# A change to a kernel

A Trainium2 kernel in raw Bass for eight cores. Each change is traced through the code before it is run; then its result is given, and at the end why.

## The inputs

From the reference program:

~~~python
D_MODEL = 2048
BATCH = 2
SEQ = 4096
DEPTH = 1
ROPE_THETA = 500000.0
EPS = 1e-6
A_GROUPS = 8
A_GROUP_DIM = 128
A_WIDTH = A_GROUPS * A_GROUP_DIM
CHUNK = 128
B_HEADS = 8
B_KV_HEADS = 2
B_HEAD_DIM = 128
B_WIDTH = B_HEADS * B_HEAD_DIM
IDX_HEADS = 16
IDX_DIM = 64
TOPK_MAX = 256
Q_BLOCK = 128
M_HEADS = 4
M_HEAD_DIM = 256
M_WIDTH = M_HEADS * M_HEAD_DIM
MEM_LEN = 256
SPLIT_SIZES = (
    A_WIDTH, A_WIDTH, A_WIDTH,
    B_WIDTH, B_KV_HEADS * B_HEAD_DIM, B_KV_HEADS * B_HEAD_DIM,
    B_WIDTH,
    IDX_HEADS * IDX_DIM, IDX_DIM, IDX_HEADS,
    M_WIDTH, M_WIDTH,
    D_MODEL, D_MODEL, D_MODEL,
)
D_IN = sum(SPLIT_SIZES)
SPLIT_OFFSETS = tuple(int(o) for o in np.cumsum(SPLIT_SIZES)[:-1])
def setup_inputs(seed: int = 0) -> dict:
    key = jax.random.key(seed)
    ks = jax.random.split(key, 24)
    f32 = jnp.float32
    nrm = lambda k, shape, scale: jax.random.normal(k, shape, f32) * scale
    L = DEPTH
    return {
        'x': jax.random.normal(ks[0], (BATCH, SEQ, D_MODEL), f32),
        'mem': jax.random.normal(ks[1], (BATCH, MEM_LEN, D_MODEL), f32),
        'positions': jnp.arange(SEQ, dtype=jnp.int32)[None, :]
                     + jax.random.randint(ks[2], (BATCH, 1), 0, 1024, dtype=jnp.int32),
        'norm_gain': 1.0 + nrm(ks[3], (L, D_MODEL), 0.01),
        'w_in': nrm(ks[4], (L, D_MODEL, D_IN), D_MODEL ** -0.5),
        'gmlp_ln_gain': 1.0 + nrm(ks[5], (L, A_WIDTH), 0.01),
        'gmlp_ln_bias': nrm(ks[6], (L, A_WIDTH), 0.01),
        'spatial_w': nrm(ks[7], (L, A_GROUPS, CHUNK, CHUNK), CHUNK ** -0.5),
        'spatial_b': 1.0 + nrm(ks[8], (L, A_GROUPS, CHUNK), 0.1),
        'w_branch_a': nrm(ks[9], (L, A_WIDTH, D_MODEL), A_WIDTH ** -0.5),
        'q_norm_gain': 1.0 + nrm(ks[10], (L, B_HEAD_DIM), 0.01),
        'k_norm_gain': 1.0 + nrm(ks[11], (L, B_HEAD_DIM), 0.01),
        'idx_k_ln_gain': 1.0 + nrm(ks[12], (L, IDX_DIM), 0.01),
        'idx_k_ln_bias': nrm(ks[13], (L, IDX_DIM), 0.01),
        'w_branch_b': nrm(ks[14], (L, B_WIDTH, D_MODEL), B_WIDTH ** -0.5),
        'mem_norm_gain': 1.0 + nrm(ks[15], (L, D_MODEL), 0.01),
        'w_mem_kv': nrm(ks[16], (L, D_MODEL, 2 * M_WIDTH), D_MODEL ** -0.5),
        'mem_q_norm_gain': 1.0 + nrm(ks[17], (L, M_HEAD_DIM), 0.01),
        'mem_k_norm_gain': 1.0 + nrm(ks[18], (L, M_HEAD_DIM), 0.01),
        'w_branch_m': nrm(ks[19], (L, M_WIDTH, D_MODEL), M_WIDTH ** -0.5),
        'w_out': nrm(ks[20], (L, D_MODEL, D_MODEL), D_MODEL ** -0.5),
    }
~~~

## The kernel

This version passes the check below. Parts that the changes do not touch are left out, as marked.

~~~python
import numpy as np
import concourse.bass as bass
import concourse.mybir as mybir
from concourse.bass_utils import run_bass_kernel_spmd
F32 = mybir.dt.float32
BF16 = mybir.dt.bfloat16
I32 = mybir.dt.int32
AF = mybir.ActivationFunctionType
ALU = mybir.AluOpType
AX = mybir.AxisListType
D = 2048
SEQ = 4096
NB = 8
NOWN = NB * 128
# ... lines 15 to 31 left out
class Signal:
    def __init__(self, nc, name, table, counted, step=1):
        self.sem = nc.alloc_semaphore(name)
        self.table = table
# ... lines 36 to 38 left out
    def mark(self, *event):
        self.n += self.step
        self.table[event] = self.n
        return self.sem
    def at(self, *event):
        return self.sem, self.table[event] if self.counted else self.table.get(event, 1)
class Banks:
# ... lines 46 to 50 left out
    def take(self, name, drained, bank=None):
        if bank is None:
            bank = self.i % self.n
            self.i += 1
        before, self.tenant[bank] = self.tenant[bank], drained
        self.where[name] = bank
        return bank, before
    def of(self, name):
        return self.where.get(name, 0)
class Mem:
# ... lines 61 to 63 left out
    def tile(self, name, free, dtype):
        free = list(free)
        size = int(np.prod(free)) * (2 if dtype == BF16 else 4)
        off = self.top
        self.top += (size + 31) // 32 * 32
        assert self.top <= SBUF_HI, f"{name}: {self.top} > {SBUF_HI}"
        t = self.nc.alloc_sbuf_tensor_at(name, [128, int(np.prod(free))], dtype, offset=off)
        ap = t[:, :]
        if len(free) == 2:
            ap = ap.rearrange("p (a b) -> p a b", a=free[0], b=free[1])
        elif len(free) == 3:
            ap = ap.rearrange("p (a b c) -> p a b c", a=free[0], b=free[1], c=free[2])
        return ap
class Prog:
    def __init__(self, nc, table, where, counted):
        self.nc = nc
        self.table = table
        self.counted = counted
        self.banks = Banks(where)
        self.PE = self.counter("pe_done")
        self.ACT = self.counter("act_done")
        self.DVE = self.counter("dve_done")
        self.POOL = self.counter("pool_done")
# ... lines 87 to 94 left out
        self.CM = self.counter("mask_in", 16)
# ... lines 96 to 100 left out
    def counter(self, name, step=1):
        return Signal(self.nc, name, self.table.setdefault(name, {}), self.counted, step)
    def declare(self):
        def di(name, shape, dt=F32):
            return self.nc.dram_tensor(name, list(shape), dt, kind="ExternalInput").ap()
# ... lines 106 to 125 left out
        self.y = self.nc.dram_tensor("y", [NOWN, D], F32, kind="ExternalOutput").ap()
    def plan(self):
        m = self.m = Mem(self.nc)
        self.psum = self.nc.alloc_psum_tensor("ps", [128, 8, 512], F32)
        self.ident = m.tile("ident", [128], BF16)
        self.ones = m.tile("ones", [128], BF16)
# ... lines 132 to 134 left out
        self.iwf = m.tile("iwf", [NB, 16], F32)
        self.cmnegb = m.tile("cmnegb", [512], BF16)
# ... lines 137 to 140 left out
        self.Vt = m.tile("Vt", [32, 256], BF16)
# ... lines 142 to 145 left out
        self.BT = m.tile("BT", [8, NOWN], BF16)
# ... lines 147 to 152 left out
        self.Sb = [m.tile("S0", [SEQ], F32)]
        b1e_top = m.top
        self.diag = [m.tile(f"diag{i}", [16, 128], BF16) for i in range(2)]
        self.negmT = m.tile("negmT", [32, 128], BF16)
        self.Sb.append(m.tile("S1", [SEQ], F32))
        m.top = b1e_top
        self.zb = [m.tile(f"zb{i}", [512], BF16) for i in range(4)]
        m.top = wbase
        self.relu = [m.tile(f"relu{i}", [512], BF16) for i in range(4)]
        self.Pb = [m.tile(f"P{i}", [512], BF16) for i in range(4)]
# ... lines 163 to 168 stand in the diff
        self.x = [m.tile(f"x{i}", [D], F32) for i in range(4)]
        assert m.top == s_top
        m.top = bt_top
        self.hTt = [m.tile(f"hTt{i}", [16, 128], BF16) for i in range(3)]
        self.kn = [m.tile(f"kn{i}", [4, 256], BF16) for i in range(2)]
        assert m.top == wbase
        m.top = s_top
        xs_top = m.top
        self.xs = [m.tile(f"xs{i}", [D], BF16) for i in range(3)]
        self.gain = m.tile("gain", [D], F32)
# ... lines 179 to 222 left out
        self.vln = m.tile("vln", [NB, 1024], BF16)
# ... lines 224 to 246 left out
    def bank(self, b):
        return self.psum[:, b, :]
    def bank_bf(self, b):
        return self.psum[:, b, :].bitcast(BF16)
# ... lines 251 to 255 left out
    def act_rows(self, e, site, bufs, t, dst, dst_free=None):
# ... lines 257 to 264 left out
        e.activation(out=sm[:, 1:2], in_=sm[:, 0:1], func=AF.Sqrt, bias=self.col(C_EPS), scale=1.0 / D).then_inc(self.ACT.mark(site, "sd", t), 1)
# ... lines 266 to 268 left out
        pb = self.bank_bf(self.banks.of((site, "tr", t, 0)))
        e.activation(out=dst[:, 0:8, :], in_=pb.rearrange("p (c t) -> p c t", c=8), func=AF.Copy).then_inc(self.ACT.mark(site, "hT", t), 1)
    def dve_rows(self, e, site, bufs, t, dst, dst_free=None):
        sm = bufs["small"][t % 4]
        e.wait_ge(*self.ACT.at(site, "sd", t))
        e.reciprocal(out=sm[:, 2:3], in_=sm[:, 1:2]).then_inc(self.DVE.mark(site, "rstd", t), 1)
# ... lines 275 to 278 left out
        e.scalar_tensor_tensor(out=bufs["xs"][t % 2], in0=bufs["x"][t % 2], scalar=sm[:, 2:3], in1=bufs["g"], op0=ALU.mult, op1=ALU.mult).then_inc(self.DVE.mark(site, "xs", t), 1)
# ... lines 280 to 282 left out
        pb = self.bank_bf(self.banks.of((site, "tr", t, 1)))
        e.tensor_copy(out=dst[:, 8:16, :], in_=pb.rearrange("p (c t) -> p c t", c=8)).then_inc(self.DVE.mark(site, "hT", t), 1)
    def pe_rows(self, e, site, bufs, t):
        e.wait_ge(*self.DVE.at(site, "xs", t))
        for half in range(2):
# ... lines 288 to 290 left out
            pb = self.bank_bf(b)
# ... lines 292 to 295 left out
    def pe_proj(self, e, name, drained, lhs, rhs, n=512, kc=16):
        b, before = self.banks.take(name, drained)
# ... lines 298 to 307 left out
    def pool_const(self, e):
        e.memset(self.identf, 0.0).then_inc(self.POOL.mark("const", 0), 1)
        e.wait_ge(*self.POOL.at("const", 0))
        e.affine_select(out=self.identf, in_=self.identf, pattern=[[-1, 128]], compare_op=ALU.not_equal, fill=1.0, base=0, channel_multiplier=1).then_inc(self.POOL.mark("const", 1), 1)
    def sp_const(self, e):
        e.dma_start(out=self.rows, in_=self.rows_d).then_inc(self.CONST.mark("rows"), 16)
        e.dma_start(out=self.cols, in_=self.cols_d).then_inc(self.CONST.mark("cols"), 16)
        e.dma_start(out=self.pow2, in_=self.pow2_d).then_inc(self.CONST.mark("all"), 16)
    def dve_const(self, e):
        e.memset(self.ones, 1.0).then_inc(self.DVE.mark("const", 0), 1)
        e.wait_ge(*self.POOL.at("const", 1))
        e.tensor_copy(out=self.ident, in_=self.identf).then_inc(self.DVE.mark("const", "all"), 1)
# ... lines 320 to 340 left out
    def pe_tr(self, e, t):
        e.wait_ge(*self.DVE.at("k", "xs", t))
        for half in range(2):
# ... lines 344 to 346 left out
            pb = self.bank_bf(b)
# ... lines 348 to 367 left out
    def pe_ktr(self, e, g):
        b, before = self.banks.take(("k", "ktr", g), (self.DVE, "k", "kT", g))
# ... lines 370 to 372 left out
        pb = self.bank_bf(b)
# ... lines 374 to 377 left out
        b, before = self.banks.take(("k", "itr", g), (self.ACT, "k", "ikT", g))
# ... lines 379 to 381 left out
        pb = self.bank_bf(b)
# ... lines 383 to 394 left out
    def act_hT(self, e, t):
# ... lines 396 to 399 left out
        pb = self.bank_bf(self.banks.of(("k", "tr", t, 0)))
# ... lines 401 to 420 left out
    def act_ikT(self, e, g):
        e.wait_ge(*self.PE.at("k", "itr", g))
        pb = self.bank_bf(self.banks.of(("k", "itr", g)))
# ... lines 424 to 471 left out
        e.reciprocal(out=sm[:, 2:3], in_=sm[:, 1:2]).then_inc(self.DVE.mark("k", "rstd", t), 1)
# ... lines 473 to 476 left out
    def dve_hT(self, e, t):
# ... lines 478 to 481 left out
        pb = self.bank_bf(self.banks.of(("k", "tr", t, 1)))
# ... lines 483 to 492 left out
    def dve_keys(self, e, t):
# ... lines 494 to 497 left out
        e.reciprocal(out=ks[:, 5:8], in_=ks[:, 5:8]).then_inc(self.DVE.mark("k", "krs", t), 1)
        e.wait_ge(*self.DVE.at("k", "krs", t))
        if tt == 0 and g >= 2:
            e.wait_ge(*self.PE.at("k", "ktr", g - 2))
            e.wait_ge(*self.POOL.at("k", "ikd", g - 2))
        for h in range(2):
            e.scalar_tensor_tensor(out=self.kn[g % 2][:, tt, h * 128:(h + 1) * 128], in0=ps[:, h * 128:(h + 1) * 128], scalar=ks[:, 6 + h:7 + h], in1=self.row(R_GK), op0=ALU.mult, op1=ALU.mult).then_inc(self.DVE.mark("k", "kn", t, h), 1)
        e.tensor_scalar(out=self.ikc[g % 2][:, tt, :], in0=ps[:, 256:320], scalar1=ks[:, 0:1], scalar2=ks[:, 5:6], op0=ALU.subtract, op1=ALU.mult).then_inc(self.DVE.mark("k", "ikn", t), 1)
    def dve_kT(self, e, g):
        e.wait_ge(*self.PE.at("k", "ktr", g))
        pb = self.bank_bf(self.banks.of(("k", "ktr", g)))
        e.tensor_copy(out=self.kT[:, :, g * 512:(g + 1) * 512], in_=pb.rearrange("p (h s) -> p h s", h=2)).then_inc(self.DVE.mark("k", "kT", g), 1)
# ... lines 510 to 525 left out
    def pool_rope(self, e, ev, x1, x2, cos, sin, tmp, before):
        a, b, c, d = tmp
        if before is not None:
            e.wait_ge(*self.POOL.at(*before))
        e.tensor_tensor(out=a, in0=x1, in1=cos, op=ALU.mult).then_inc(self.POOL.mark(*ev, "r", 0), 1)
        e.tensor_tensor(out=b, in0=x2, in1=sin, op=ALU.mult).then_inc(self.POOL.mark(*ev, "r", 1), 1)
        e.tensor_tensor(out=c, in0=x2, in1=cos, op=ALU.mult).then_inc(self.POOL.mark(*ev, "r", 2), 1)
        e.tensor_tensor(out=d, in0=x1, in1=sin, op=ALU.mult).then_inc(self.POOL.mark(*ev, "r", 3), 1)
        e.wait_ge(*self.POOL.at(*ev, "r", 3))
        e.tensor_tensor(out=x1, in0=a, in1=b, op=ALU.subtract).then_inc(self.POOL.mark(*ev, "r", 4), 1)
        e.tensor_tensor(out=x2, in0=c, in1=d, op=ALU.add).then_inc(self.POOL.mark(*ev), 1)
    def pool_kv(self, e):
        e.wait_ge(*self.ACT.at("k", "trig", 1))
        e.wait_ge(*self.CONST.at("all"))
        for g in range(8):
# ... lines 541 to 543 left out
            e.tensor_tensor(out=ikc, in0=ikc, in1=self.row(R_GIK).unsqueeze(1).to_broadcast([128, 4, 64]), op=ALU.mult).then_inc(self.POOL.mark("k", "ikg", g), 1)
            e.wait_ge(*self.POOL.at("k", "ikg", g))
            e.tensor_tensor(out=ikc, in0=ikc, in1=self.row(R_BIK).unsqueeze(1).to_broadcast([128, 4, 64]), op=ALU.add).then_inc(self.POOL.mark("k", "ikb", g), 1)
            kn = self.kn[g % 2].rearrange("p t (h d) -> p t h d", h=2)
            cosk = self.cos24[:, ts, 0:16].unsqueeze(2).to_broadcast([128, 4, 2, 16])
            sink = self.sin24[:, ts, 0:16].unsqueeze(2).to_broadcast([128, 4, 2, 16])
# ... lines 550 to 553 left out
            e.wait_ge(*self.POOL.at("k", "irope", g))
            if g >= 1:
                e.wait_ge(*self.PE.at("k", "itr", g - 1))
            e.tensor_copy(out=self.ikd.rearrange("p t (y d) -> p t y d", y=2), in_=ikc.unsqueeze(2).to_broadcast([128, 4, 2, 64])).then_inc(self.POOL.mark("k", "ikd", g), 1)
# ... lines 558 to 576 left out
    def pe_qtr(self, e, u):
        b, before = self.banks.take(("q", "tr", u), (self.DVE, "q", "T", u) if u < 16 else (self.ACT, "q", "T", u))
        if before:
            e.wait_ge(*before[0].at(*before[1:]))
        e.wait_ge(*self.POOL.at("q", "rope", u))
        pb = self.bank_bf(b)
        for c in range(4):
            i = e.transpose(out=pb[:, c * 128:(c + 1) * 128], in_=self.qn[u % 4][:, c * 128:(c + 1) * 128], identity=self.ident)
        i.then_inc(self.PE.mark("q", "tr", u), 1)
    def act_q(self, e):
        for u in range(34):
            if u < 32:
                ch, i, qs = self.q_where(u)
                ps = self.bank(self.banks.of(("q", "raw", u)))
                e.wait_ge(*self.PE.at("q", "raw", u))
                if u < 16:
                    if u >= 4:
                        e.wait_ge(*self.PE.at("q", "tr", u - 4))
                    e.activation(out=self.qn[u % 4], in_=ps, func=AF.Copy).then_inc(self.ACT.mark("q", "n", u), 1)
                else:
# ... lines 597 to 599 left out
                    for h in range(4):
# ... lines 601 to 604 left out
                        e.activation(out=self.qsq, in_=ps[:, h * 128:(h + 1) * 128], func=AF.Square, scale=float(128 ** -0.5), accum_out=ss[:, h:h + 1]).then_inc(self.ACT.mark("q", "sq", u, h), 1)
                    e.wait_ge(*self.ACT.at("q", "sq", u, 3))
                    e.activation(out=ss[:, 4:8], in_=ss[:, 0:4], func=AF.Sqrt, bias=self.col(C_EPS), scale=1.0).then_inc(self.ACT.mark("q", "sd", u), 1)
# ... lines 608 to 611 left out
    def act_qT(self, e, u):
        ch, i, qs = self.q_where(u)
        e.wait_ge(*self.PE.at("q", "tr", u))
        pb = self.bank_bf(self.banks.of(("q", "tr", u)))
        e.activation(out=self.qT[:, 4 * (ch - 2):4 * (ch - 1), qs], in_=pb[:, 0:512].rearrange("p (c t) -> p c t", c=4), func=AF.Copy).then_inc(self.ACT.mark("q", "T", u), 1)
    def dve_q(self, e):
        e.tensor_scalar(out=self.gqs, in0=self.row(R_GQ), scalar1=float(128 ** -0.5), scalar2=None, op0=ALU.mult).then_inc(self.DVE.mark("gqs"), 1)
        for u in range(2, 34):
            if u == 2:
                self.dve_kT(e, 7)
            if 16 <= u < 32:
                ps = self.bank(self.banks.of(("q", "raw", u)))
                ss = self.qss[u % 2]
                e.wait_ge(*self.ACT.at("q", "sd", u))
                e.reciprocal(out=ss[:, 8:12], in_=ss[:, 4:8]).then_inc(self.DVE.mark("q", "rs", u), 1)
                e.wait_ge(*self.DVE.at("q", "rs", u))
# ... lines 628 to 630 left out
                for h in range(4):
                    e.scalar_tensor_tensor(out=self.qn[u % 4][:, h * 128:(h + 1) * 128], in0=ps[:, h * 128:(h + 1) * 128], scalar=ss[:, 8 + h:9 + h], in1=self.gqs, op0=ALU.mult, op1=ALU.mult).then_inc(self.DVE.mark("q", "n", u, h), 1)
            if u < 18:
                ch, i, qs = self.q_where(u - 2)
                e.wait_ge(*self.PE.at("q", "tr", u - 2))
                pb = self.bank_bf(self.banks.of(("q", "tr", u - 2)))
                e.tensor_copy(out=self.iqT[:, 4 * ch:4 * ch + 4, qs], in_=pb[:, 0:512].rearrange("p (c t) -> p c t", c=4)).then_inc(self.DVE.mark("q", "T", u - 2), 1)
    def pool_q(self, e):
        e.dma_start(out=self.cmnegb, in_=self.cmneg_d).then_inc(self.CM.mark("all"), 16)
        for u in range(32):
# ... lines 641 to 645 left out
                nh, hd, f0 = 8, 8, 16
            else:
                e.wait_ge(*self.DVE.at("q", "n", u, 3))
                nh, hd, f0 = 4, 16, 0
            qn = self.qn[u % 4].rearrange("p (h d) -> p h d", h=nh)
            cos = self.cos24[:, 4 * i, f0:f0 + hd].unsqueeze(1).to_broadcast([128, nh, hd])
            sin = self.sin24[:, 4 * i, f0:f0 + hd].unsqueeze(1).to_broadcast([128, nh, hd])
            tmp = [r[:, u % 2 * 64:u % 2 * 64 + 64].rearrange("p (h d) -> p h d", h=nh) for r in self.rt]
            self.pool_rope(e, ("q", "rope", u), qn[:, :, 0:hd], qn[:, :, hd:2 * hd], cos, sin, tmp, ("q", "rope", u - 2) if u >= 2 else ("k", "ikd", 7))
    def idx_steps(self, i):
# ... lines 656 to 708 stand in the diff
        hi0, lo0, mid, cnt, tmp, thr = (self.bis[:, j:j + 1] for j in range(6))
        DVE = self.DVE
        e.wait_ge(*self.ACT.at("S", i, i))
        e.tensor_reduce(out=hi0, in_=Sv, axis=AX.X, op=ALU.max).then_inc(DVE.mark("hi", i), 1)
        ls = slice(i * 512, (i + 1) * 512)
        e.tensor_scalar(out=self.lmin, in0=S[:, ls], scalar1=-1.0e29, scalar2=2.0e30, op0=ALU.is_lt, op1=ALU.mult).then_inc(DVE.mark("lm", i), 1)
        e.wait_ge(*DVE.at("lm", i))
        e.tensor_tensor(out=self.lmin, in0=self.lmin, in1=S[:, ls], op=ALU.add).then_inc(DVE.mark("lm2", i), 1)
        e.wait_ge(*DVE.at("lm2", i))
        e.tensor_reduce(out=lo0, in_=self.lmin, axis=AX.X, op=ALU.min).then_inc(DVE.mark("lo", i), 1)
        e.wait_ge(*DVE.at("lo", i))
        if i > 0:
            e.tensor_reduce(out=tmp, in_=S[:, 0:i * 512], axis=AX.X, op=ALU.min).then_inc(DVE.mark("lo2", i), 1)
# ... lines 722 to 724 left out
        e.tensor_tensor(out=tmp, in0=lo0, in1=lo0, op=ALU.mult).then_inc(DVE.mark("b1", i), 1)
        e.wait_ge(*DVE.at("b1", i))
        e.scalar_tensor_tensor(out=tmp, in0=hi0, scalar=hi0, in1=tmp, op0=ALU.mult, op1=ALU.add).then_inc(DVE.mark("b2", i), 1)
        e.wait_ge(*DVE.at("b2", i))
        e.tensor_scalar(out=tmp, in0=tmp, scalar1=1.0, scalar2=-1.0e-4, op0=ALU.add, op1=ALU.mult).then_inc(DVE.mark("b3", i), 1)
# ... lines 730 to 736 left out
        e.tensor_scalar(out=self.wtab, in0=self.pow2, scalar1=tmp, scalar2=None, op0=ALU.mult).then_inc(DVE.mark("b7", i), 1)
        e.wait_ge(*DVE.at("b7", i))
        e.tensor_tensor(out=mid, in0=lo0, in1=self.wtab[:, 0:1], op=ALU.add).then_inc(DVE.mark("mid", i, -1), 1)
        for k in range(NIT):
# ... lines 741 to 743 left out
            e.tensor_scalar(out=tmp, in0=cnt, scalar1=TOPK - 0.5, scalar2=self.wtab[:, k:k + 1], op0=ALU.is_ge, op1=ALU.mult).then_inc(DVE.mark("up", i, k), 1)
# ... lines 745 to 747 left out
        e.tensor_tensor(out=thr, in0=mid, in1=self.wtab[:, NIT:NIT + 1], op=ALU.subtract).then_inc(DVE.mark("thr", i), 1)
        e.wait_ge(*DVE.at("thr", i))
        nt = 4 * (i + 1)
        for c8 in range((nt + 7) // 8):
            n8 = min(8, nt - c8 * 8)
            if c8 > 0:
                e.wait_ge(*self.PE.at("mT", i, c8 - 1))
            e.tensor_scalar(out=self.negc[:, 0:n8 * 128], in0=S[:, c8 * 1024:c8 * 1024 + n8 * 128], scalar1=thr, scalar2=-30000.0, op0=ALU.is_lt, op1=ALU.mult).then_inc(DVE.mark("negc", i, c8), 1)
            e.wait_ge(*self.PE.at("mT", i, c8))
            if i >= 1 and c8 == 0:
# ... lines 758 to 837 stand in the diff
        return (n // 2 % 4 + n % 2) % 2 == 0
    def gate_sig(self, n):
        return self.DVE if self.gate_on_vector(n) else self.POOL
    def pe_gate(self, e, site, j0):
        for n in range(16):
            ch, c, hs = self.gate_where(n)
            j = j0 + ch
            if n % 8 == 0:
                e.wait_ge(*self.W[j % 2].at("w", j))
            wc = (c % 4) * 128
            self.pe_proj(e, (site, "z", n), (self.ACT, site, "z", n), lambda k: self.wbuf[j % 2][:, k, wc:wc + 128], lambda k: self.hT[:, k, hs])
    def act_gate(self, e, site, zb):
        for n in range(16):
# ... lines 851 to 853 left out
            e.activation(out=zb[n % 4], in_=self.bank(self.banks.of((site, "z", n))), func=AF.Silu).then_inc(self.ACT.mark(site, "z", n), 1)
    def dve_gate(self, e, site, zb, XT):
        for n in range(16):
            if self.gate_on_vector(n):
                ch, c, hs = self.gate_where(n)
                e.wait_ge(*self.ACT.at(site, "z", n))
                e.tensor_tensor(out=XT[:, c, hs], in0=XT[:, c, hs], in1=zb[n % 4], op=ALU.mult).then_inc(self.DVE.mark(site, "gated", n), 1)
    def pool_gate_unit(self, e, site, zb, XT, n):
        if not self.gate_on_vector(n):
            ch, c, hs = self.gate_where(n)
            e.wait_ge(*self.ACT.at(site, "z", n))
            e.tensor_tensor(out=XT[:, c, hs], in0=XT[:, c, hs], in1=zb[n % 4], op=ALU.mult).then_inc(self.POOL.mark(site, "gated", n), 1)
    def pool_gate_b(self, e):
        for j in (5, 6):
            self.pool_w(e, j, self.w_in, O_BZ + (j - 5) * 512, 512, None)
        for n in range(16):
            self.pool_gate_unit(e, "B", self.zb, self.BT, n)
# ... lines 871 to 882 left out
    def pe_mnorm(self, e, site, u, n):
        b, before = self.banks.take((site, "ss", u), (self.ACT, site, "ln", u))
        if before:
            e.wait_ge(*before[0].at(*before[1:]))
        for dc in range(2):
            e.wait_ge(*self.ACT.at(site, "sq", u, dc))
            i = e.matmul(self.bank(b)[:, 0:n], lhsT=self.ones, rhs=self.msq[2 * (u % 2) + dc][:, 0:n], start=(dc == 0), stop=(dc == 1))
        i.then_inc(self.PE.mark(site, "ss", u), 1)
    def act_mnorm(self, e, site, u, n):
        for dc in range(2):
# ... lines 893 to 895 left out
            elif site == "mq":
                e.wait_ge(*self.PE.at("km", "ss", u + 2))
            e.activation(out=self.msq[2 * (u % 2) + dc][:, 0:n], in_=self.bank(self.banks.of((site, "raw", u, dc)))[:, 0:n], func=AF.Square).then_inc(self.ACT.mark(site, "sq", u, dc), 1)
# ... lines 899 to 902 left out
        elif site == "mq":
            e.wait_ge(*self.DVE.at("km", "n", u + 2, 1))
        e.activation(out=sd, in_=self.bank(self.banks.of((site, "ss", u)))[:, 0:n], func=AF.Ln, bias=self.col(C_EPS), scale=1.0 / 256).then_inc(self.ACT.mark(site, "ln", u), 1)
        e.wait_ge(*self.ACT.at(site, "ln", u))
        e.activation(out=sd, in_=sd, func=AF.Exp, scale=-0.5).then_inc(self.ACT.mark(site, "rstd", u), 1)
    def dve_mnorm(self, e, site, u, n, dst, gain):
        e.wait_ge(*self.ACT.at(site, "rstd", u))
        for dc in range(2):
            e.scalar_tensor_tensor(out=dst(dc), in0=self.bank(self.banks.of((site, "raw", u, dc)))[:, 0:n], scalar=gain[:, dc:dc + 1], in1=self.msd[u % 2][:, 0:n], op0=ALU.mult, op1=ALU.mult).then_inc(self.DVE.mark(site, "n", u, dc), 1)
    def pe_mem(self, e):
# ... lines 913 to 941 left out
        for u in range(8):
            h, hs = u // 2, slice((u % 2) * 512, (u % 2 + 1) * 512)
            for mt in range(2):
                b, before = self.banks.take(("ml", u, mt), (self.ACT, "mP", u, mt))
# ... lines 946 to 950 left out
            b, before = self.banks.take(("ms", u), (self.DVE, "mrs", u))
# ... lines 952 to 965 left out
    def act_mem(self, e):
# ... lines 967 to 971 left out
        for ch in range(2):
            for mt in range(2):
                e.wait_ge(*self.PE.at("vm", ch, mt))
                e.activation(out=self.vm[:, mt, ch * 512:(ch + 1) * 512], in_=self.bank(self.banks.of(("vm", ch, mt))), func=AF.Copy).then_inc(self.ACT.mark("vm", ch, mt), 1)
        for u in range(8):
            self.act_mnorm(e, "mq", u, 512)
        for u in range(8):
            for mt in range(2):
# ... lines 980 to 982 left out
                e.activation(out=self.mP[mt], in_=self.bank(self.banks.of(("ml", u, mt))), func=AF.Exp).then_inc(self.ACT.mark("mP", u, mt), 1)
        self.act_gate(e, "M", self.zm)
    def dve_mem(self, e):
        e.tensor_scalar(out=self.gms[:, 0:2], in0=self.col(C_GMQ0, 2), scalar1=float(256 ** -0.5), scalar2=None, op0=ALU.mult).then_inc(self.DVE.mark("gms"), 1)
# ... lines 987 to 994 left out
        for u in range(8):
            h, hs = u // 2, slice((u % 2) * 512, (u % 2 + 1) * 512)
            rs = self.mrs[u % 2]
# ... lines 998 to 1069 left out
    def dve_gmlp(self, e):
        e.wait_ge(*self.POOL.at("tril"))
        e.tensor_copy(out=self.wsT, in_=self.wsf).then_inc(self.DVE.mark("wsT"), 1)
        for i in range(NB):
# ... lines 1074 to 1080 left out
            e.reciprocal(out=sm[:, 15:16], in_=sm[:, 14:15]).then_inc(self.DVE.mark("vrs", i), 1)
            e.wait_ge(*self.DVE.at("vrs", i))
            if i >= 3:
                e.wait_ge(*self.POOL.at("vln", i - 3))
            e.tensor_scalar(out=self.vt[i % 3], in0=self.gv, scalar1=sm[:, 12:13], scalar2=sm[:, 15:16], op0=ALU.subtract, op1=ALU.mult).then_inc(self.DVE.mark("vn", i), 1)
        e.wait_ge(*self.LN.at("all"))
        e.wait_ge(*self.ACT.at("A", "u", 15))
        e.wait_ge(*self.POOL.at("vln", NB - 1))
        for i in range(NB):
            qs = slice(i * 128, (i + 1) * 128)
            for gh in range(2):
                t1 = self.vt[(i * 2 + gh) % 3][:, 0:512]
                e.wait_ge(*self.PE.at("sg", i, gh))
                e.tensor_tensor(out=t1, in0=self.bank(self.banks.of(("sg", i, gh))), in1=self.sbt[:, gh * 4:(gh + 1) * 4, :].rearrange("p g t -> p (g t)"), op=ALU.add).then_inc(self.DVE.mark("sgb", i, gh), 1)
                e.wait_ge(*self.DVE.at("sgb", i, gh))
                e.tensor_tensor(out=self.AT[:, gh * 4:(gh + 1) * 4, qs], in0=t1.rearrange("p (g t) -> p g t", g=4), in1=self.AT[:, gh * 4:(gh + 1) * 4, qs], op=ALU.mult).then_inc(self.DVE.mark("sgu", i, gh), 1)
        e.wait_ge(*self.DVE.at("sgu", NB - 1, 1))
# ... lines 1098 to 1101 left out
    def pool_merge(self, e):
        branches = ((O_GA, self.w_a), (O_GB, self.w_b), (O_GM, self.w_m))
        for n in range(96):
# ... lines 1105 to 1112 left out
            if bi > 0:
                e.wait_ge(*self.DVE.at("gy", n))
                dst = self.accm[:, nn, hs] if bi == 1 else self.mergedT[:, nq * 4 + nn, hs]
                if bi == 2:
                    e.wait_ge(*self.POOL.at("merged", n - 8))
                e.tensor_tensor(out=dst, in0=self.accm[:, nn, hs], in1=self.sg[n % 3], op=ALU.add).then_inc(self.POOL.mark("merged", n), 1)
    def pe_merge(self, e):
        for n in range(96):
            qb, nq, bi, nn, hs = self.merge_where(n)
            j = 21 + qb
            XT = (self.AT, self.BT, self.MT)[bi]
# ... lines 1124 to 1129 left out
    def merge_free(self, n):
        return self.DVE.at("gy", n) if self.merge_where(n)[2] == 0 else self.POOL.at("merged", n)
    def act_merge(self, e):
        for n in range(96):
# ... lines 1134 to 1136 left out
            e.activation(out=self.sg[n % 3], in_=self.bank(self.banks.of(("g", n))), func=AF.Sigmoid).then_inc(self.ACT.mark("sg", n), 1)
    def dve_merge(self, e):
        for n in range(96):
# ... lines 1140 to 1143 left out
            if bi == 0:
                dst = self.accm[:, nn, hs]
                if nq >= 1:
                    e.wait_ge(*self.POOL.at("merged", n - 8))
            e.tensor_tensor(out=dst, in0=self.bank(self.banks.of(("y", n))), in1=self.sg[n % 3], op=ALU.mult).then_inc(self.DVE.mark("gy", n), 1)
    def out_where(self, n):
        dch, i = n // NB, n % NB
# ... lines 1151 to 1167 left out
    def dve_out(self, e):
        for n in range(32):
# ... lines 1170 to 1173 left out
            e.tensor_tensor(out=self.ot[n % 3], in0=self.bank(self.banks.of(("out", n))), in1=self.xo[n % 3], op=ALU.add).then_inc(self.DVE.mark("res", n), 1)
# ... lines 1175 to 1194 left out
    def scalar_program(self, e):
# ... lines 1196 to 1198 left out
        self.act_dsa(e)
# ... lines 1200 to 1209 left out
    def vector_program(self, e):
# ... lines 1211 to 1214 left out
        self.dve_dsa(e)
        self.stage_end(e, 2)
        self.dve_gate(e, "B", self.zb, self.BT)
        self.stage_end(e, 3)
        self.dve_mem(e)
        self.stage_end(e, 4)
        self.dve_gmlp(e)
        self.stage_end(e, 5)
        self.dve_merge(e)
        self.stage_end(e, 6)
        self.dve_out(e)
    def gpsimd_program(self, e):
        self.pool_const(e)
        self.pool_wkv(e)
# ... lines 1229 to 1234 stand in the diff
        self.pool_mem(e)
        self.stage_end(e, 4)
        self.pool_gmlp(e)
        self.stage_end(e, 5)
        self.pool_merge(e)
        self.stage_end(e, 6)
        self.pool_out(e)
    def sync_program(self, e):
        self.sp_kv(e)
        self.stage_end(e, 1)
# ... lines 1245 to 1254 left out
def build_program():
    table, where = {}, {}
    for counted in (False, True):
        nc = bass.Bass("TRN2", target_bir_lowering=False)
        prog = Prog(nc, table, where, counted)
# ... lines 1260 to 1273 left out
def _get_prog():
    if not _PROG:
        _PROG.append(build_program())
    return _PROG[0]
def make_in_maps(x, mem, positions, norm_gain, w_in, gmlp_ln_gain, gmlp_ln_bias, spatial_w, spatial_b, w_branch_a,
# ... lines 1279 to 1303 left out
    for c in range(8):
        b, j = c // 4, c % 4
        own = np.concatenate([np.arange((j + 4 * i) * 128, (j + 4 * i + 1) * 128) for i in range(NB)])
        tiles = [[4 * i + j] + [4 * i + q for q in range(4) if q != j] for i in range(NB)]
        order = np.concatenate([np.arange(t * 128, (t + 1) * 128) for grp in tiles for t in grp])
        cm = np.zeros((128, 4, 128), np.float32)
        for n, q in enumerate(tiles[0]):
            if q > j:
                cm[:, n, :] = NEG
            elif q == j:
                cm[:, n, :] = np.where(tt[None, :] <= tt[:, None], 0.0, NEG)
        m = dict(shared)
        m["xall"] = np.ascontiguousarray(x[b][order])
        m["xown"] = np.ascontiguousarray(x[b][own])
        m["pos"] = np.ascontiguousarray(positions[b][order].reshape(32, 128).T)
        m["memx"] = mem[b]
        m["cmneg"] = cm.reshape(128, 512)
        in_maps.append(m)
    return in_maps
def kernel(**inputs):
# ... lines 1324 to 1327 left out
    for c in range(8):
        b, j = c // 4, c % 4
        yc = np.asarray(res.results[c]["y"])
        for i in range(NB):
# ... lines 1332 to 1334 left out
~~~

## The check

Each version is built for the chip and then run in the instruction-level simulator with its race detector on. The run must end, and the outputs must be finite and agree with the reference within bounds. A version can fail by a data race, a semaphore race, a deadlock, NaN or inf, wrong values, a read of memory that it has not written, or a refusal by the build. The simulator fills memory that was never written with NaN and refuses most reads of bytes that still belong to an earlier tile. The race detector takes semaphore waits and drains, with what follows from them, as order. Queue order serves between TensorE's matmuls and transposes, except in the row-tile case below; on another engine it does not order a compute instruction's write after an earlier compute instruction's read, whatever the distance. It also counts as data races, when nothing orders them, two engines on one PSUM bank and 32-partition quadrant, reads included; two matmuls from different row tiles of one tiling mode into one bank and quadrant; and two Pool instructions in which different Q7 cores both read or both write the same 16 partitions, the cores being counted from each operand's start partition. A wait on an engine's compute instruction covers its earlier compute instructions. Most reads of SBUF or PSUM bytes last written under another tensor's name are refused, padding included.

## Change 1, to the kernel above

~~~diff
--- before.py
+++ after.py
@@ -163,6 +163,7 @@
         self.negc = m.tile("negc", [1024], BF16)
         self.lmin = m.tile("lmin", [512], F32)
         self.rsum = [m.tile(f"rsum{i}", [512], F32) for i in range(2)]
+        self.osb = [m.tile(f"osb{i}", [512], F32) for i in range(2)]
         self.junkb = m.tile("junkb", [SEQ], BF16)
         assert m.top <= b1_top
         m.top = b1_top
@@ -656,53 +657,86 @@
         return [(c, h) for c in range(i + 1) for h in range(16)]
     def att_steps(self, i):
         return [(kvh, kt) for kvh in range(2) for kt in range(4 * (i + 1))]
-    def relu_no(self, i, n):
-        return 16 * (i * (i + 1) // 2) + n
+    def idx_back(self, i, n, back):
+        n -= back
+        while n < 0 and i > 0:
+            i -= 1
+            n += 16 * (i + 1)
+        return (i, n) if n >= 0 else None
+    def att_back(self, i, n, back):
+        n -= back
+        while n < 0 and i > 0:
+            i -= 1
+            n += 8 * (i + 1)
+        return (i, n) if n >= 0 else None
+    def idx_ticks(self, i):
+        ticks = [("prod0", i, 0)]
+        for n, (c, h) in enumerate(self.idx_steps(i)):
+            ticks.append(("idx", i, n))
+            if h == 1 and c > 0:
+                ticks.append(("S", i, c - 1))
+        return ticks + [("S", i, i)]
+    def att_ticks(self, i):
+        nt = 4 * (i + 1)
+        ticks = [("mask", i, c8) for c8 in range((nt + 7) // 8)] + [("logit0", i, 0)]
+        for n in range(2 * nt):
+            if n == nt:
+                ticks.append(("fin", i, 0))
+            ticks.append(("att", i, n))
+        return ticks + [("fin", i, 1)]
+    def dsa_order(self):
+        order = self.idx_ticks(0) + self.idx_ticks(1)
+        for i in range(NB):
+            a = self.att_ticks(i)
+            b = self.idx_ticks(i + 2) if i + 2 < NB else []
+            na = nb = 0
+            while na < len(a) or nb < len(b):
+                if nb == len(b) or (na < len(a) and na * len(b) <= nb * len(a)):
+                    order.append(a[na])
+                    na += 1
+                else:
+                    order.append(b[nb])
+                    nb += 1
+        return order
     def pe_prod(self, e, i, n):
         c, h = self.idx_steps(i)[n]
         p, sub = h // 2, h % 2
         half = slice(sub * 64, (sub + 1) * 64)
-        b, before = self.banks.take(("prod", i, n), (self.ACT, "relu", i, n), (0, 1, 5)[n % 3])
+        b, before = self.banks.take(("prod", i, n), (self.ACT, "relu", i, n), n % 2)
         if before:
             e.wait_ge(*before[0].at(*before[1:]))
         e.matmul(self.bank(b), lhsT=self.iqT[half, p, i * 128:(i + 1) * 128], rhs=self.ikT[half, c * 512:(c + 1) * 512], start=True, stop=True).then_inc(self.PE.mark("prod", i, n), 1)
-    def pe_idx(self, e, i):
+    def pe_idx(self, e, i, n):
         steps = self.idx_steps(i)
-        dg = self.diag[i % 2]
-        e.wait_ge(*self.DVE.at("diag", i))
-        self.pe_prod(e, i, 0)
-        self.pe_prod(e, i, 1)
-        for n, (c, h) in enumerate(steps):
-            last = c == i
-            if h == 0:
-                b, before = self.banks.take(("score", i, c), (self.ACT, "S", i, c), 2 + c % 2)
-                if before:
-                    e.wait_ge(*before[0].at(*before[1:]))
-            e.wait_ge(*self.ACT.at("relu", i, n))
-            m = e.matmul(self.bank(b), lhsT=dg[:, h, :], rhs=self.relu[n % 4], start=(h == 0), stop=(h == 15 and not last))
-            m.then_inc(self.PE.mark("wsum", i, n), 1)
-            if h == 15 and last:
-                e.wait_ge(*self.CM.at("all"))
-                e.matmul(self.bank(b), lhsT=self.ident, rhs=self.cmnegb, start=False, stop=True).then_inc(self.PE.mark("score", i, c), 1)
-            elif h == 15:
-                self.PE.table[("score", i, c)] = self.PE.n
-            if n + 2 < len(steps):
-                self.pe_prod(e, i, n + 2)
-    def act_idx(self, e, i):
-        for n, (c, h) in enumerate(self.idx_steps(i)):
-            e.wait_ge(*self.PE.at("prod", i, n))
-            if n >= 4:
-                e.wait_ge(*self.PE.at("wsum", i, n - 4))
-            e.activation(out=self.relu[n % 4], in_=self.bank(self.banks.of(("prod", i, n))), func=AF.Relu).then_inc(self.ACT.mark("relu", i, n), 1)
-            if h == 15:
-                if i >= 2:
-                    e.wait_ge(*self.DVE.at("negc", i - 2, (4 * (i - 1) + 7) // 8 - 1))
-                e.wait_ge(*self.PE.at("score", i, c))
-                e.activation(out=self.Sb[i % 2][:, c * 512:(c + 1) * 512], in_=self.bank(self.banks.of(("score", i, c))), func=AF.Copy).then_inc(self.ACT.mark("S", i, c), 1)
-    def dve_diag(self, e, i):
+        c, h = steps[n]
+        last = c == i
+        if h == 0:
+            b, before = self.banks.take(("score", i, c), (self.ACT, "S", i, c), (2, 7)[c % 2])
+            if before:
+                e.wait_ge(*before[0].at(*before[1:]))
+        b = self.bank(self.banks.of(("score", i, c)))
+        e.wait_ge(*self.ACT.at("relu", i, n))
+        e.matmul(b, lhsT=self.diag[i % 2][:, h, :], rhs=self.relu[n % 4], start=(h == 0), stop=(h == 15 and not last)).then_inc(self.PE.mark("wsum", i, n), 1)
+        if h == 15 and last:
+            e.wait_ge(*self.CM.at("all"))
+            e.matmul(b, lhsT=self.ident, rhs=self.cmnegb, start=False, stop=True).then_inc(self.PE.mark("masked", i), 1)
+        if n + 2 < len(steps):
+            self.pe_prod(e, i, n + 2)
+    def act_relu(self, e, i, n):
+        e.wait_ge(*self.PE.at("prod", i, n))
+        back = self.idx_back(i, n, 4)
+        if back:
+            e.wait_ge(*self.PE.at("wsum", *back))
+        e.activation(out=self.relu[n % 4], in_=self.bank(self.banks.of(("prod", i, n))), func=AF.Relu).then_inc(self.ACT.mark("relu", i, n), 1)
+    def act_score(self, e, i, c):
         if i >= 2:
-            e.wait_ge(*self.PE.at("score", i - 2, i - 2))
-        e.tensor_tensor(out=self.diag[i % 2], in0=self.ident.unsqueeze(1).to_broadcast([128, 16, 128]), in1=self.iwf[:, i, :].unsqueeze(2).to_broadcast([128, 16, 128]), op=ALU.mult).then_inc(self.DVE.mark("diag", i), 1)
+            e.wait_ge(*self.DVE.at("negc", i - 2, (4 * (i - 1) + 7) // 8 - 1))
+        e.wait_ge(*(self.PE.at("masked", i) if c == i else self.PE.at("wsum", i, 16 * c + 15)))
+        e.activation(out=self.Sb[i % 2][:, c * 512:(c + 1) * 512], in_=self.bank(self.banks.of(("score", i, c))), func=AF.Copy).then_inc(self.ACT.mark("S", i, c), 1)
+    def pool_diag(self, e, i):
+        if i >= 2:
+            e.wait_ge(*self.PE.at("masked", i - 2))
+        e.tensor_tensor(out=self.diag[i % 2], in0=self.ident.unsqueeze(1).to_broadcast([128, 16, 128]), in1=self.iwf[:, i, :].unsqueeze(2).to_broadcast([128, 16, 128]), op=ALU.mult).then_inc(self.POOL.mark("diag", i), 1)
     def dve_bis(self, e, i):
         S, nk = self.Sb[i % 2], 512 * (i + 1)
         Sv = S[:, 0:nk]
@@ -758,80 +792,89 @@
                 e.wait_ge(*self.PE.at("sum", i - 1, 8 * i - 1))
             pb = self.bank_bf(self.banks.of(("mT", i, c8)))
             e.tensor_copy(out=self.negmT[:, c8 * 8:c8 * 8 + n8, :], in_=pb[:, 0:n8 * 128].rearrange("p (c t) -> p c t", c=n8)).then_inc(DVE.mark("negmT", i, c8), 1)
-    def pe_mask(self, e, i):
-        nt = 4 * (i + 1)
-        for c8 in range((nt + 7) // 8):
-            n8 = min(8, nt - c8 * 8)
-            b, before = self.banks.take(("mT", i, c8), (self.DVE, "negmT", i, c8), 4 + c8 % 2)
-            if before:
-                e.wait_ge(*before[0].at(*before[1:]))
-            e.wait_ge(*self.DVE.at("negc", i, c8))
-            pb = self.bank_bf(b)
-            for t8 in range(n8):
-                m = e.transpose(out=pb[:, t8 * 128:(t8 + 1) * 128], in_=self.negc[:, t8 * 128:(t8 + 1) * 128], identity=self.ident)
-            m.then_inc(self.PE.mark("mT", i, c8), 1)
+    def pe_mask(self, e, i, c8):
+        n8 = min(8, 4 * (i + 1) - c8 * 8)
+        b, before = self.banks.take(("mT", i, c8), (self.DVE, "negmT", i, c8), 3 + c8 % 2)
+        if before:
+            e.wait_ge(*before[0].at(*before[1:]))
+        e.wait_ge(*self.DVE.at("negc", i, c8))
+        pb = self.bank_bf(b)
+        for t8 in range(n8):
+            m = e.transpose(out=pb[:, t8 * 128:(t8 + 1) * 128], in_=self.negc[:, t8 * 128:(t8 + 1) * 128], identity=self.ident)
+        m.then_inc(self.PE.mark("mT", i, c8), 1)
     def pe_logit(self, e, i, n):
         kvh, kt = self.att_steps(i)[n]
-        b, before = self.banks.take(("logit", i, n), (self.ACT, "P", i, n), 4 + n % 2)
+        b, before = self.banks.take(("logit", i, n), (self.ACT, "P", i, n), 3 + n % 2)
         if before:
             e.wait_ge(*before[0].at(*before[1:]))
         lg4 = self.bank(b).rearrange("p (h t) -> p h t", h=4)
         e.matmul(lg4, lhsT=self.kT[:, kvh, kt * 128:(kt + 1) * 128], rhs=self.qT[:, 4 * kvh:4 * kvh + 4, i * 128:(i + 1) * 128], start=True, stop=False)
         e.wait_ge(*self.DVE.at("negmT", i, kt // 8))
         e.matmul(lg4, lhsT=self.ident, rhs=self.negmT[:, kt, :].unsqueeze(1).to_broadcast([128, 4, 128]), start=False, stop=True).then_inc(self.PE.mark("logit", i, n), 1)
-    def pe_att(self, e, i):
+    def pe_att(self, e, i, n):
         nt = 4 * (i + 1)
-        steps = self.att_steps(i)
-        self.pe_logit(e, i, 0)
-        for n, (kvh, kt) in enumerate(steps):
-            if kt == 0:
-                bo, before = self.banks.take(("o", i, kvh), (self.DVE, "BT", i, kvh), 6 if kvh == 0 else 2)
+        kvh, kt = self.att_steps(i)[n]
+        if n + 1 < 2 * nt:
+            self.pe_logit(e, i, n + 1)
+        if kt == 0:
+            for name, bank in (("o", 5), ("os", 6)):
+                b, before = self.banks.take((name, i, kvh), (self.ACT, name, i, kvh), bank)
                 if before:
                     e.wait_ge(*before[0].at(*before[1:]))
-                bs, before = self.banks.take(("os", i, kvh), (self.DVE, "rsum", i, kvh), 7 if kvh == 0 else 3)
-                if before:
-                    e.wait_ge(*before[0].at(*before[1:]))
-            if n + 1 < len(steps):
-                self.pe_logit(e, i, n + 1)
-            e.wait_ge(*self.ACT.at("P", i, n))
-            e.matmul(self.bank(bo), lhsT=self.Vt[:, kt, kvh * 128:(kvh + 1) * 128], rhs=self.Pb[n % 4], start=(kt == 0), stop=(kt == nt - 1))
-            e.matmul(self.bank(bs), lhsT=self.ones, rhs=self.Pb[n % 4], start=(kt == 0), stop=(kt == nt - 1)).then_inc(self.PE.mark("sum", i, n), 1)
-    def act_att(self, e, i):
-        for n in range(len(self.att_steps(i))):
-            e.wait_ge(*self.PE.at("logit", i, n))
-            if n >= 4:
-                e.wait_ge(*self.PE.at("sum", i, n - 4))
-            elif i >= 1:
-                e.wait_ge(*self.PE.at("sum", i - 1, 8 * i - 1))
-            e.activation(out=self.Pb[n % 4], in_=self.bank(self.banks.of(("logit", i, n))), func=AF.Exp).then_inc(self.ACT.mark("P", i, n), 1)
-    def dve_att(self, e, i):
-        nt = 4 * (i + 1)
-        for kvh in range(2):
-            e.wait_ge(*self.PE.at("sum", i, (kvh + 1) * nt - 1))
-            rs = self.rsum[kvh]
-            e.reciprocal(out=rs, in_=self.bank(self.banks.of(("os", i, kvh)))).then_inc(self.DVE.mark("rsum", i, kvh), 1)
-            e.wait_ge(*self.DVE.at("rsum", i, kvh))
-            e.tensor_tensor(out=self.BT[:, 4 * kvh:4 * kvh + 4, i * 128:(i + 1) * 128], in0=self.bank(self.banks.of(("o", i, kvh))).rearrange("p (h t) -> p h t", h=4), in1=rs.rearrange("p (h t) -> p h t", h=4), op=ALU.mult).then_inc(self.DVE.mark("BT", i, kvh), 1)
+        e.wait_ge(*self.ACT.at("P", i, n))
+        e.matmul(self.bank(5), lhsT=self.Vt[:, kt, kvh * 128:(kvh + 1) * 128], rhs=self.Pb[n % 4], start=(kt == 0), stop=(kt == nt - 1))
+        e.matmul(self.bank(6), lhsT=self.ones, rhs=self.Pb[n % 4], start=(kt == 0), stop=(kt == nt - 1)).then_inc(self.PE.mark("sum", i, n), 1)
+    def act_p(self, e, i, n):
+        e.wait_ge(*self.PE.at("logit", i, n))
+        back = self.att_back(i, n, 4)
+        if back:
+            e.wait_ge(*self.PE.at("sum", *back))
+        e.activation(out=self.Pb[n % 4], in_=self.bank(self.banks.of(("logit", i, n))), func=AF.Exp).then_inc(self.ACT.mark("P", i, n), 1)
+    def act_fin(self, e, i, kvh):
+        e.wait_ge(*self.PE.at("sum", i, 4 * (i + 1) * (kvh + 1) - 1))
+        if i >= 1:
+            e.wait_ge(*self.POOL.at("BT", i - 1, kvh))
+        e.activation(out=self.osb[kvh], in_=self.bank(5), func=AF.Copy).then_inc(self.ACT.mark("o", i, kvh), 1)
+        e.activation(out=self.rsum[kvh], in_=self.bank(6), func=AF.Ln).then_inc(self.ACT.mark("os", i, kvh), 1)
+        e.wait_ge(*self.ACT.at("os", i, kvh))
+        e.activation(out=self.rsum[kvh], in_=self.rsum[kvh], func=AF.Exp, scale=-1.0).then_inc(self.ACT.mark("rs", i, kvh), 1)
+    def pool_fin(self, e, i, kvh):
+        e.wait_ge(*self.ACT.at("rs", i, kvh))
+        four = lambda ap: ap.rearrange("p (h t) -> p h t", h=4)
+        e.tensor_tensor(out=self.BT[:, 4 * kvh:4 * kvh + 4, i * 128:(i + 1) * 128], in0=four(self.osb[kvh]), in1=four(self.rsum[kvh]), op=ALU.mult).then_inc(self.POOL.mark("BT", i, kvh), 1)
     def pe_dsa(self, e):
-        self.pe_idx(e, 0)
+        for kind, i, n in self.dsa_order():
+            if kind == "prod0":
+                e.wait_ge(*self.POOL.at("diag", i))
+                self.pe_prod(e, i, 0)
+                self.pe_prod(e, i, 1)
+            elif kind == "idx":
+                self.pe_idx(e, i, n)
+            elif kind == "mask":
+                self.pe_mask(e, i, n)
+            elif kind == "logit0":
+                self.pe_logit(e, i, 0)
+            elif kind == "att":
+                self.pe_att(e, i, n)
+    def act_dsa(self, e):
+        for kind, i, n in self.dsa_order():
+            if kind == "idx":
+                self.act_relu(e, i, n)
+            elif kind == "S":
+                self.act_score(e, i, n)
+            elif kind == "att":
+                self.act_p(e, i, n)
+            elif kind == "fin":
+                self.act_fin(e, i, n)
+    def dve_dsa(self, e):
         for i in range(NB):
-            if i + 1 < NB:
-                self.pe_idx(e, i + 1)
-            self.pe_mask(e, i)
-            self.pe_att(e, i)
-    def act_dsa(self, e):
-        self.act_idx(e, 0)
-        for i in range(NB):
-            if i + 1 < NB:
-                self.act_idx(e, i + 1)
-            self.act_att(e, i)
-    def dve_dsa(self, e):
-        self.dve_diag(e, 0)
-        for i in range(NB):
-            if i + 1 < NB:
-                self.dve_diag(e, i + 1)
             self.dve_bis(e, i)
-            self.dve_att(e, i)
+    def pool_dsa(self, e):
+        for kind, i, n in self.dsa_order():
+            if kind == "prod0":
+                self.pool_diag(e, i)
+            elif kind == "fin":
+                self.pool_fin(e, i, n)
     def gate_where(self, n):
         return n // 8, n // 2, slice((n % 2) * 512, (n % 2 + 1) * 512)
     def gate_on_vector(self, n):
@@ -1229,6 +1272,7 @@
         self.pool_kv(e)
         self.pool_q(e)
         self.stage_end(e, 1)
+        self.pool_dsa(e)
         self.stage_end(e, 2)
         self.pool_gate_b(e)
         self.stage_end(e, 3)
~~~

### Trace

1. Hunks in order.
   - `plan`: `osb`, two [512] F32 tiles (4096 bytes), between `rsum` and `junkb`.
   - Helpers: `relu_no` goes; `idx_back`, `att_back`, the tick lists and `dsa_order` arrive.
   - Index part: products move to banks 0, 1, scores to 2, 7; `("score",…)` marks give way to `wsum` and `masked`; ACT splits into `act_relu`/`act_score`; the diagonal moves from DVE to Pool.
   - Attention: mT and logits in banks 3, 4; o in 5, os in 6; ACT drains them (`act_fin`), Pool writes BT; DVE keeps only `dve_bis`.
   - Pool program: `pool_dsa` before `stage_end(e, 2)`.

2. Space. From `wbase` the list was relu 4096, Pb 4096, negc 2048, lmin 2048, rsum 4096, junkb 8192, thus 24576 bytes; now 28672. The line defining `b1_top` is left out. The gate uses two `wbuf` of [16, 512] BF16, 32768 bytes, but their placement is not printed, so the total cannot be closed. The printed lines give no refusal.

3. Order, first trips. `dsa_order` starts with index blocks 0 and 1 entire, then interleaves attention i with index i+2. For i=0, the attention list has 1+1+8+2 = 12 entries and index 2 has 1+48+3 = 52. The tie goes to attention, so `mask(0,0)` comes first and then `prod0(2)`. PE at `idx(i,n)` waits `relu(i,n)`, and ACT at that tick waits `prod(i,n)`, issued at PE's tick n-2 or at `prod0`. All ACT and PE waits so far point backwards in the common list.

4. Can ACT's score tick wait forever on DVE? `act_score(i,c)` waits the last `negc` of i-2, and DVE's later `negc` waits `mT(i-2, c8-1)`. For i=7, attention 5 has 3+1+48+2 = 54 entries and index 7 has 137. `S(7,0)` stands at index 19, by which time about 19·54/137, seven or eight attention entries, are out; all three masks are among the first three. For i=4, two masks stand in front of 29 entries and about six are out. The masks themselves wait on `negc(i,c8)`, which needs `S(i,i)`, part of a list finished before attention i begins. DVE's `negmT(i,0)` waits `sum(i-1, 8*i-1)`, also earlier. No cycle forms.

5. Score banks. c=0 in bank 2, c=1 in 7, c=2 in 2 again. At `idx(i,32)` the take waits `S(i,0)`, whose tick follows `idx(i,17)`. Crossing i, the preceding list closes with `S(i,i)`. ACT reads after `wsum(i,16c+15)`, or after `masked(i)` for the last chunk, where `cmnegb` is added. Each score bank holds one group, opened at h == 0.

6. Products and row tiles. Even n uses the lower 64 partitions and bank 0, odd n the upper half and bank 1. A bank's product row tile never alternates, and `pe_prod(n+2)` follows the wait for `relu(i,n)`. Full-height matmuls use other banks during this stage, and inherited tenants are waited for by `take`. No row-tile conflict.

7. Relu and P slots. Index blocks have 16(i+1) steps and attention blocks 8(i+1), both multiples of four, so slot n%4 continues across blocks. `idx_back(1,0,4)` gives (0,12); slot 0 was read by `wsum(0,12)`. `att_back(1,0,4)` gives (0,4), again slot 0. Both waits name the right reader.

8. Logit banks. `logit(i,n+1)` takes the bank of `P(i,n-1)`, one ACT tick earlier; `logit(i,0)` takes bank 3 from mT and waits `negmT`. DVE's copy out is therefore finished before PE writes. PE issues logit n+1 before it waits `P(i,n)`, and ACT needs only logit n, so the lookahead cannot block itself.

9. Output banks. At i=0, nt=4: n=0 opens 5 and 6; `sum(0,3)` ends kvh 0; `fin(0,0)` stands in front of `att(0,4)`. ACT copies bank 5, applies Ln to bank 6 and marks `o` and `os`; PE at n=4 waits both before `start=True`. The final `fin(7,1)` waits `sum(7,63)`. Since the o matmul is issued before the marked sum matmul and PE completes in order, the wait covers it. `bank(5)` and `bank(6)` agree with the takes.

10. `rsum` and `osb`: are they overwritten early? For i≥1 ACT first waits `POOL.at("BT", i - 1, kvh)`, whose instruction read both. The in-place Exp follows `e.wait_ge(*self.ACT.at("os", i, kvh))`, and Pool follows `rs`, which covers the Copy. Both names are written before their first read. As values, exp(-ln s) equals 1/s within the activation tables' error, small beside bf16; s was already a divisor. The Trainium skill's ScalarE page warns of known trouble with that engine's Reciprocal, which this code does not use.

11. Pool. `diag` inputs are bf16 and F32 in SBUF with free-dim broadcasts, and BT reads two F32 SBUF tiles. No PSUM operand appears, which the Trainium skill's PSUM page forbids for GpSimd. Operands are whole 128-partition tiles, so each core keeps its own partitions. `diag[i % 2]` is rewritten after `masked(i-2)`, past every reader. PE waits `diag(i)` at `prod0`.

12. Removed waits. PE formerly waited for DVE's `diag(0)`, which also covered DVE's writes of `iqT`. Now: PE's transposes in stage 1 wait `q rope`, and rope 31 waits DVE's `("q","n",31,3)`, issued after the last `iqT` copy, `T(15)` at u=17. That chain covers iqT and the earlier `kT`. DVE also loses `dve_att` between bisections: `hi0`, `lmin` and `tmp` were last touched before the waited `thr`; `thr` and `negc` are released by the wait on `mT(i,c8)`; `negmT` by `sum(i-1,…)`.

13. BT into stage 3. DVE and Pool gate units read BT now written by Pool. `stage_end`'s body is left out; Pool already passed through it at stages 1 and 4, and the call stands after `pool_dsa`. PE's first write of `zb` via ACT likewise lies past it. Correction: `zb` is written by ACT's Silu, PE only feeds it; the boundary is the same. No printed line still reads `("score",…)` on PE, `diag`, `BT` or `rsum` on DVE, or `relu_no`.

14. Weighing. No fault follows from printed lines. The riskiest new access is ACT's overwrite of `osb`/`rsum` beneath Pool's BT multiply, closed by the wait on `("BT", i - 1, kvh)`. What remains open is the unprinted `b1_top` bound and the unprinted stage boundary. The forecast is a pass.

Verdict before the run: it passes the check (chance of passing: 83 in 100).

### Result

The version passed the check. It also gave the right result on a Trainium2 chip.

## Why change 1 passed

A near version deadlocked:

~~~text
DeadlockException: Deadlock detected!
simulate(): machine quiescent with 5 timeline(s) still parked — deadlock:
  Core 0: PE waits for ACT, ACT waits for PE.
  Core 0: PE is stuck at I-3167 (EventSemaphore, just before kernel.py:825): act_done (Sem101) is 437 and must be >= 441. ACT I-13805 (Activation, kernel.py:730) would add 1, but comes 2 instructions after I-13803, where ACT is stuck; 1122 more instructions would add to it.
[cut]
~~~

From that version to this one:

~~~diff
--- before.py
+++ after.py
@@ -681,7 +681,7 @@
         ticks = [("mask", i, c8) for c8 in range((nt + 7) // 8)] + [("logit0", i, 0)]
         for n in range(2 * nt):
-            ticks.append(("att", i, n))
             if n == nt:
                 ticks.append(("fin", i, 0))
+            ticks.append(("att", i, n))
         return ticks + [("fin", i, 1)]
     def dsa_order(self):
~~~

The weakest place is the output drain. `pe_att` at kt == 0 waits for ACT's `o` and `os` before reopening banks 5 and 6, and those marks come from `act_fin`. In the passing list `("fin", i, 0)` stands before `("att", i, nt)`. ACT therefore meets the drain at an earlier tick than PE's wait, and its own wait, `sum(0,3)` for i=0, was issued at `att(0,3)`.

The near version puts `att` first. For i=0, `att(0,4)` becomes entry 6 and `fin(0,0)` entry 7 of 12. Against the 52 index entries, five ticks fall between them: `idx(2,24)` to `idx(2,28)`. PE, parked at `att(0,4)`, has issued products only up to 25. ACT finishes relu 24 and 25 and parks at relu 26. Relu 26, 27, 28 and `o` are four marks, which matches 437 against 441. The Activation two instructions past ACT's stuck one is relu 26, after its waits for `prod` and `wsum`. The message names no tuple, so this pair is likely, though the count fits exactly.

The rule comes from the code and the message: PE and ACT walk one list in order, so a wait must not name a later tick that the other engine cannot reach.

The trace in hindsight. Step 9 decided it: `fin(0,0)` before `att(0,4)`, with both marks waited for.

Step 3 is false in "All ACT and PE waits so far point backwards": PE's wait for `relu(i,n)` in `pe_idx` names ACT's activation at the same tick. It is safe because that product was issued earlier.

Step 4 is false in "about six are out" for i=4: 19·29/86 is 6.4, so entries 0 to 6, seven, are out. The conclusion stands, since two masks come first.

Step 8 is too narrow in "ACT needs only logit n": `act_p` also waits for the `sum` four steps back. PE issued that one at an earlier tick, so the conclusion stands.

Step 2 (`b1_top`) and step 13 (`stage_end`) rested on left-out lines. The build and run settle both doubts for this version, and the chip result was right.

To carry over. When two engines walk one interleaved tick list, place the tick that drains a bank before the tick whose wait needs that drain, and count how many other ticks fall between them against the lookahead already issued.
